# A change to a kernel

A Trainium2 kernel in Tile. Each change is traced through the code before it is run; then its result is given, and at the end why.

## The inputs

From the reference program:

~~~python
D_MODEL = 2048
BATCH = 1
SEQ = 256
DEPTH = 1
DEC_BATCH = 8
DEC_SEQ = 4
PAST_LEN = 2048
PAGE_SIZE = 128
D_MIX = 2 * D_MODEL
D_SSD = D_MIX // 2
SSD_HEAD_DIM = 64
SSD_HEADS = D_SSD // SSD_HEAD_DIM
SSD_GROUPS = 4
SSD_STATE = 128
SSD_CHUNK = 128
CONV_W = 4
CONV_DIM = D_SSD + 2 * SSD_GROUPS * SSD_STATE
D_CM = D_MIX - D_SSD
CM_GROUPS = 16
CM_GROUP_DIM = D_CM // CM_GROUPS
CM_CHUNK = 128
D_FF = -(-(8 * D_MODEL) // (3 * 256)) * 256
D_PLE = 256
D_IN = 2 * D_SSD + 2 * SSD_GROUPS * SSD_STATE + SSD_HEADS + 2 * D_CM
EPS = 1e-6
kernel_name = "hybrid_ssd_chunkmlp_decoder_step"
_first_inputs = setup_inputs
~~~

The reference program's inputs, by name, type and shape:

~~~text
x_prompt: float32 [1, 256, 2048]
x_sample: float32 [8, 4, 2048]
state_ssm: float32 [1, 8, 32, 64, 128]
state_conv: float32 [1, 8, 3, 3072]
p_prompt: float32 [1, 1, 256, 256]
p_sample: float32 [1, 8, 4, 256]
g_mix: float32 [1, 2048]
w_in: float32 [1, 2048, 9248]
conv_w: float32 [1, 4, 3072]
conv_b: float32 [1, 3072]
dt_bias: float32 [1, 32]
a_log: float32 [1, 32]
d_skip: float32 [1, 32]
g_ssd: float32 [1, 2048]
g_cm: float32 [1, 2048]
w_s: float32 [1, 16, 128, 128]
b_s: float32 [1, 16, 128]
w_out: float32 [1, 4096, 2048]
g_ffn: float32 [1, 2048]
w_gate: float32 [1, 2048, 5632]
w_up: float32 [1, 2048, 5632]
w_down: float32 [1, 5632, 2048]
g_pg: float32 [1, 2048]
w_pg: float32 [1, 2048, 2048]
w_ple: float32 [1, 256, 2048]
g_final: float32 [2048]
~~~

## The kernel

This version passes the check below. Parts that the changes do not touch are left out, as marked.

~~~python
import math
from contextlib import ExitStack
import numpy as np
import concourse.bass as bass
import concourse.tile as tile
from concourse import mybir
from concourse._compat import with_exitstack
F32 = mybir.dt.float32
F32R = mybir.dt.float32r
I32 = mybir.dt.int32
AF = mybir.ActivationFunctionType
ALU = mybir.AluOpType
PSUM = bass.MemoryType.PSUM
P = 128
# ... lines 15 to 28 stand in the diff
                o_y, o_ssmp, o_conv, o_ssms, o_v):
    nc = tc.nc
    cp = ctx.enter_context(tc.tile_pool(name="const", bufs=1))
    st = ctx.enter_context(tc.tile_pool(name="stream", bufs=3))
    sp = ctx.enter_context(tc.tile_pool(name="slabs", bufs=1))
    pa = ctx.enter_context(tc.tile_pool(name="pacc", bufs=3, space=PSUM))
    pb = ctx.enter_context(tc.tile_pool(name="pbig", bufs=5, space=PSUM))
    def slab(dt=F32, name="slab", tag="slab"):
        return sp.tile([P, NT], dt, tag=tag, name=name, bufs=SLOTS[tag])
    def big(name="pb"):
        return pb.tile([P, 512], F32, tag="pb", name=name)
    def small(shape, name, bufs=1, dt=F32):
        return cp.tile(shape, dt, tag=name, name=name, bufs=bufs)
    def r3(ap, b):
        return ap.rearrange("p (a b) -> p a b", b=b)
    def bc_in(ap, n):
        return ap.unsqueeze(2).to_broadcast([ap.shape[0], ap.shape[1], n])
    def bc_mid(ap, n):
        return ap.unsqueeze(1).to_broadcast([ap.shape[0], n, ap.shape[1]])
    def f32(ap):
        return ap.bitcast(F32)
    def rsqrt_compact(ss, n, eps, name, part=None):
        x = small([P, 3], name + "x")
        y = small([P, 3], name + "y")
        t = small([P, 3], name + "t")
        if part is None:
            nc.vector.tensor_scalar(x, ss, 1.0 / n, eps, op0=ALU.mult, op1=ALU.add)
        else:
            nc.vector.scalar_tensor_tensor(x, ss, 1.0 / n, part, op0=ALU.mult, op1=ALU.add)
        nc.vector.tensor_scalar(t.bitcast(I32), x.bitcast(I32), 1, None, op0=ALU.logical_shift_right)
        nc.vector.tensor_scalar(y.bitcast(I32), t.bitcast(I32), -1, 0x5F3759DF, op0=ALU.mult, op1=ALU.add)
        for _ in range(3):
            nc.vector.tensor_mul(t, y, y)
# ... lines 62 to 76 stand in the diff
    def bcast_tokens(r, keep_psum=False):
        ps = big()
# ... lines 79 to 86 stand in the diff
        nc.scalar.copy(o, ps[:, :NT])
        return o
    LONG = ("ah", "al")
    class SumSq:
        def __init__(self):
            self.acc = None
        def add(self, x, scratch=None):
            if self.acc is None:
                self.acc = slab(name="sacc", tag="sacc")
                nc.scalar.activation(self.acc, x, AF.Square)
# ... lines 97 to 103 stand in the diff
        else:
            hi, lo = make(F32R, "hi"), make(F32R, "lo")
        if gain is not None:
            nc.scalar.activation(hi, x, AF.Identity, scale=gain)
            nc.vector.scalar_tensor_tensor(lo, x, gain, f32(hi), op0=ALU.mult, op1=ALU.subtract)
        elif const is not None:
            nc.scalar.activation(hi, x, AF.Copy, scale=const)
            nc.vector.scalar_tensor_tensor(lo, x, const, f32(hi), op0=ALU.mult, op1=ALU.subtract)
        else:
            nc.scalar.copy(hi, x)
# ... lines 114 to 129 stand in the diff
        wh, wl = w[0][:, k * P:(k + 1) * P], w[1][:, k * P:(k + 1) * P]
# ... lines 131 to 148 stand in the diff
    dtals = small([P, 64], "dtal")
    scv = small([P, 24, 8, 3], "scv")
    cvo = small([P, 24, 9, 3], "cvo")
    ones = small([P, P], "ones")
    T1, U, ident = (csts[:, c:c + P] for c in (C_T1, C_U, C_I))
    I4 = csts[:, C_I4:C_I4 + 32]
    rmask = csts[:, C_RM:C_RM + 8]
    TsR, UsR = csts[0:32, C_TS:C_TS + P], csts[0:32, C_US:C_US + P]
    Ts, Us = TsR[:, 0:32], UsR[:, 0:32]
    bmask = csts[:, C_BM:C_BM + 256]
    def vcol(base, i):
        return vecs[:, base + i:base + i + 1]
    warm = small([P, 1], "warm")
    nc.gpsimd.memset(ones, 1.0)
# ... lines 163 to 223 stand in the diff
    dtAl = small([P, 3, 32], "dtAl", dt=F32R)
    Ur = small([P, P], "Ur", dt=F32R)
    dec = small([P, 3, 32], "dec")
# ... lines 227 to 235 stand in the diff
        nc.vector.tensor_copy(r3(df[:, NT:384], 32), bc_mid(df[:, 256:288], 3))
        pd = big("pd")
        for c in range(3):
# ... lines 239 to 246 stand in the diff
        nc.vector.reciprocal(w, w)
        nc.vector.tensor_mul(w, w, t)
        nc.vector.tensor_mul(s, w, w)
        nc.vector.tensor_scalar_mul(t, s, 1.0 / 17.0)
        for j in (15, 13, 11, 9, 7, 5, 3):
            nc.vector.scalar_tensor_tensor(t, t, 1.0 / j, s, op0=ALU.add, op1=ALU.mult)
        nc.vector.scalar_tensor_tensor(t, t, 1.0, w, op0=ALU.add, op1=ALU.mult)
        nc.vector.tensor_scalar_max(x, x, 0.0)
        nc.vector.scalar_tensor_tensor(dt, t, 2.0, x, op0=ALU.mult, op1=ALU.add)
        ea = small([P, 32], "ea")
        nc.scalar.activation(ea, dtals[:, 32:64], AF.Exp)
        nc.vector.scalar_tensor_tensor(dtA, dt, -1.0, bc_mid(ea, 3), op0=ALU.mult, op1=ALU.mult)
        nc.vector.tensor_copy(dtAh, dtA)
        nc.vector.tensor_sub(dtAl, dtA, f32(dtAh))
        nc.scalar.copy(Ur, U)
    def decay_work():
        ps = big("pdec")
        nc.tensor.matmul(ps[:, 0:64], lhsT=U, rhs=dtA[:, 0:2], start=True, stop=True)
        nc.tensor.matmul(ps[:, 64:96], lhsT=UsR, rhs=dtA[0:32, 2], start=True, stop=True)
        nc.tensor.matmul(ps[:, 96:128], lhsT=T1, rhs=dtA[:, 1], start=True, stop=True)
        nc.tensor.matmul(ps[:, 128:160], lhsT=TsR, rhs=dtA[0:32, 2], start=True, stop=True)
        nc.tensor.matmul(ps[:, 160:192], lhsT=ones, rhs=dtA[:, 1], start=True, stop=True)
        nc.scalar.activation(dec.rearrange("p a b -> p (a b)"), ps[:, 0:96], AF.Exp)
        nc.scalar.activation(Etm.rearrange("p a b -> p (a b)"), ps[:, 96:160], AF.Exp)
        nc.scalar.activation(dec1, ps[:, 160:192], AF.Exp)
    def decay_sample():
        ps = big("pdec")
        for b in range(8):
            nc.tensor.matmul(ps[:, 192 + 32 * b:224 + 32 * b], lhsT=rmask[0:32, b:b + 1].to_broadcast([32, P]),
                             rhs=dtA[0:32, 2], start=True, stop=True)
        nc.scalar.activation(decS.rearrange("p a b -> p (a b)"), ps[:, 192:448], AF.Exp)
# ... lines 278 to 305 stand in the diff
            return sd.tile(shape, dtp, tag=name, name=name, bufs=bufs)
        xs = [conv[4 * g + j] for j in range(4)]
        Bf, Cf = conv.pop(16 + g), conv.pop(20 + g)
        hs = slice(8 * g, 8 * g + 8)
# ... lines 310 to 320 stand in the diff
            nc.tensor.matmul(ps, lhsT=Ur, rhs=R[0], start=True, stop=False)
            nc.tensor.matmul(ps, lhsT=Ur, rhs=R[1], start=False, stop=True)
            M = T([P, 512], "M", 4)
            nc.scalar.activation(M, ps, AF.Exp)
            return M
        def mask(M, c):
            nc.vector.tensor_mul(r3(M, P), r3(M, P), bc_mid(cbm[:, c], 4))
        def x_tm(src, c):
            ps = big()
            for j in range(4):
                nc.tensor.transpose(cols(ps, j), src[j], ident)
# ... lines 332 to 338 stand in the diff
            for j in range(4):
                for e in range(2):
                    h = 2 * j + e
                    nc.tensor.matmul(py[64 * e:64 * e + 64, j * P:(j + 1) * P], lhsT=xd[:, h * 64:h * 64 + 64],
                                     rhs=cols(M[h // 4], h % 4), start=True, stop=yoE is None)
                if yoE is not None:
                    nc.tensor.matmul(cols(py, j), lhsT=cols(yoE, j), rhs=ident, start=False, stop=True)
            for j in range(4):
                o = cols(xs[j], c)
                nc.vector.scalar_tensor_tensor(o, o, vcol(V_DSK, 4 * g + j), cols(py, j), op0=ALU.mult, op1=ALU.add)
        def scaled(ps, e):
            o = T([P, 512], "yoE", 1)
# ... lines 351 to 372 stand in the diff
        xrep = [rep4(sd, xs[j][:, 256:288]) for j in range(4)]
        yield
        ps = big()
        for c in range(2):
            nc.tensor.matmul(cols(ps, c), lhsT=cols(Bf, c), rhs=cols(Cf, c), start=True, stop=True)
        nc.tensor.matmul(ps[0:32, 256:288], lhsT=Bf[:, 256:288], rhs=Cf[:, 256:288], start=True, stop=True)
        cbm = T([P, 2, P], "cbm")
        cbs = T([32, 32], "cbs")
        nc.vector.tensor_mul(cbm, r3(ps[:, 0:256], P), bc_mid(T1, 2))
        nc.vector.tensor_mul(cbs, ps[0:32, 256:288], Ts)
        M0 = [seg(r) for r in R0]
        ps = big()
        for c in range(2):
            nc.tensor.transpose(cols(ps, c), cols(Bf, c), ident)
        nc.tensor.transpose(cols(ps, 2), brep, ident)
        btm = T([P, 256], "btm")
# ... lines 389 to 395 stand in the diff
            mask(m, 0)
        yield
        M1 = [seg(r) for r in R1]
        xd1, xw1 = x_tm([cols(x, 1) for x in xs], 1)
        ps = big()
        nc.tensor.matmul(ps, lhsT=cols(btm, 0), rhs=xw0, start=True, stop=True)
        S = T([P, 512], "S")
        nc.scalar.copy(S, ps)
# ... lines 404 to 416 stand in the diff
        nc.gpsimd.dma_start(o_ssmp[:, 512 * g:512 * g + 512], S)
        ps = big()
        nc.tensor.matmul(ps[0:32, 0:256], lhsT=Us, rhs=Rs.rearrange("p a b -> p (a b)"), start=True, stop=True)
        Msm = T([32, 8, 32], "Msm")
# ... lines 421 to 441 stand in the diff
            for e in range(2):
                h = 2 * j + e
                nc.tensor.matmul(py[64 * e:64 * e + 64, j * 32:j * 32 + 32], lhsT=xdr[0:32, h * 64:h * 64 + 64],
                                 rhs=Msm[:, h], start=True, stop=False, tile_position=(0, 64 * e))
            nc.tensor.matmul(py[:, j * 32:j * 32 + 32], lhsT=cols(yoS, j), rhs=I4, start=False, stop=True)
        for j in range(4):
# ... lines 448 to 467 stand in the diff
        rb = bcast_tokens(r)
        for j in range(4):
            i = 4 * g + j
            y = conv.pop(i)
            nc.vector.tensor_mul(y, y, rb)
# ... lines 473 to 483 stand in the diff
    vv = {}
    ss = {}
# ... lines 486 to 493 stand in the diff
        wss = mp.tile([P, KD, 4, 4], F32, name="wss")
        w = mp.tile([P, KD, P], F32, name="wsr")
        b = mp.tile([P, KD, P], F32, name="bsr")
        nc.gpsimd.dma_start(bss, bsS)
# ... lines 498 to 504 stand in the diff
        sS = sS_box[0] = mp.tile([P, KD, 32], F32, name="sS")
        r = rstd_compact(nv.acc, 2048.0, 4.0 * EPS, "rv")
        vts = {}
        def to_tokens(g):
            v = vv.pop(g)
            ps = big()
            for c in range(2):
                nc.tensor.transpose(ps[:, c * P:(c + 1) * P], v[:, c * P:(c + 1) * P], ident)
# ... lines 513 to 525 left out
        rb = bcast_tokens(r)
        nc.vector.tensor_mul(vS, vS, bc_mid(rb[:, 256:288], KD))
        nc.gpsimd.dma_start(o_v, vS)
        v4 = vS.rearrange("p g (b t) -> p g b t", t=4)
        s4 = sS.rearrange("p g (b t) -> p g b t", t=4)
        tm = mp.tile([P, KD, 8], F32, name="tm")
# ... lines 532 to 539 stand in the diff
            to_tokens(g)
            mix(g - 1)
            to_tokens(g + 1)
            yield
        mix(KD - 2)
# ... lines 545 to 552 stand in the diff
        for _ in range(n):
            while side:
                try:
                    next(side[0])
# ... lines 557 to 634 stand in the diff
            k = i - len(us) + 1
            u_tile(k, us.pop(0))
    advance(100)
# ... lines 638 to 650 stand in the diff
    ple = []
    def embedding():
        def keep(dt, name):
            return hp.tile([P, NT], dt, tag="u", name=name, bufs=4)
        p_act = []
        for k in range(2):
            pin = hp.tile([P, NT], F32, tag="g2", name="pin", bufs=3)
# ... lines 658 to 667 stand in the diff
                        mm3(ps, w, 2 * j + k, p_act[k], k == 0, k == 1)
                    o = fp.tile([P, NT], F32, tag="ple", name="ple", bufs=16)
                    nc.scalar.copy(o, ps)
                    ple.append(o)
    ng = SumSq()
    g_act = []
    rs = None
    for half in range(2):
# ... lines 676 to 686 stand in the diff
            nc.vector.tensor_mul(G, pg, rs)
# ... lines 688 to 699 stand in the diff
                ng.add(h[:, m])
                if m == 9:
                    embedding()
# ... lines 703 to 709 stand in the diff
        if rs is None:
            rs = bcast_tokens(r)
        for k in range(m + 1 - len(wait), m + 1):
            ps = wait.pop(0)
            G = hp.tile([P, NT], F32, tag="g2", name="G", bufs=3)
            nc.vector.tensor_mul(G, ps, rs)
            nc.scalar.activation(G, G, AF.Tanh, scale=0.5)
            nc.vector.scalar_tensor_tensor(G, G, 1.0, ple[k], op0=ALU.add, op1=ALU.mult)
            nc.vector.scalar_tensor_tensor(h[:, k], G, 0.5, h[:, k], op0=ALU.mult, op1=ALU.add)
            if k < KD - 1:
                no.add(h[:, k], scratch=G)
                if k == KD - 2:
                    part = small([P, 3], "part")
# ... lines 723 to 729 stand in the diff
    nc.scalar.copy(rp, rs)
    for q in range(8):
        hq = h[:, 2 * q:2 * q + 2]
        if q % 3 == 2:
            nc.gpsimd.tensor_mul(hq, hq, bc_mid(rp, 2))
        else:
            nc.vector.tensor_mul(hq, hq, bc_mid(rs, 2))
# ... lines 737 to 747 left out
    same = (a[:, None] // 4) == (tok[None, :] // 4)
# ... lines 749 to 757 left out
def _layout(a):
# ... lines 759 to 767 left out
    wa = np.concatenate([xbc, z, _tiles(wo[:2048]), v, u, _tiles(wo[2048:]), gu,
                         _tiles(f["w_pg"][0])])
    dn = f["w_down"][0]
    wd = np.stack([_tiles(dn[:2816]), _tiles(dn[2816:])])
    wple = _tiles(f["w_ple"][0]).reshape(2, 8, P, 2, P).transpose(0, 2, 1, 3, 4).reshape(2, P, 2048)
# ... lines 773 to 776 left out
    dtal = np.broadcast_to(np.concatenate([f["dt_bias"][0], f["a_log"][0]]), (P, 64))
    h0 = f["state_ssm"][0].transpose(3, 0, 1, 2).reshape(P, 2, 4, 4, 512).transpose(3, 1, 0, 2, 4)
    ws = f["w_s"][0]
    bs = f["b_s"][0]
    out = dict(
        xT=x.T.reshape(16, P, NT).transpose(1, 0, 2), wa=wa, wd=wd, wple=wple,
        pT=p.T.reshape(2, P, NT).transpose(1, 0, 2), vec=vec, cst=_consts(),
        wdt=w_in[:, 5120:5152].reshape(16, P, 32).transpose(1, 0, 2), dtal=dtal,
        sconv=f["state_conv"][0].reshape(8, 3, 24, P).transpose(3, 2, 0, 1), h0T=h0,
# ... lines 786 to 792 left out
def kernel(**inputs):
# ... lines 794 to 798 left out
    for name in _INS:
        a = lay[name]
        arrays[f"in_{name}_dram"] = a
        args.append(nc.dram_tensor(f"in_{name}_dram", a.shape, mybir.dt.from_np(a.dtype), kind="ExternalInput").ap())
    for i, (shape, dtype) in enumerate(_OUTS):
        dt = mybir.dt.from_np(np.dtype(dtype))
        args.append(nc.dram_tensor(f"out_{i}_dram", shape, dt, kind="ExternalOutput").ap())
# ... lines 806 to 816 left out
~~~

## The check

Each version is built for the chip and then run in the instruction-level simulator with its race detector on. The run must end, and the outputs must be finite and agree with the reference within bounds. A version can fail by a data race, a semaphore race, a deadlock, NaN or inf, wrong values, a read of memory that it has not written, or a refusal by the build. The simulator fills memory that was never written with NaN and refuses most reads of bytes that still belong to an earlier tile. Tile gives a tile its slot at its first write; tiles of one tag take their slots in the order in which the code first writes them, while other ready work may be reordered; a deadlock over slots is found when the kernel is built.

## Change 1, to the kernel above

~~~diff
--- before.py
+++ after.py
@@ -15,14 +15,16 @@
 NT = 288
 KD = 16
 EPS = 1e-6
-SLOTS = dict(ah=16, al=16, slab=34, rs=2, sacc=2, ta=2, td=2)
+AHEAD = 120
+SLOTS = dict(ah=16, al=16, slab=36, rs=1, sacc=2, ta=3, td=2)
 GELU_A = math.sqrt(0.044715)
 GELU_B = math.sqrt(2.0 / math.pi)
 V_MIX, V_FFN, V_PG, V_FIN, V_SSD, V_CM, V_DSK, V_CB, V_CW = 0, 16, 32, 48, 64, 80, 96, 112, 136
 NVEC = 232
 C_T1, C_U, C_I, C_I4, C_RM, C_TS, C_US, C_BM = 0, 128, 256, 384, 416, 424, 552, 680
 NCST = 936
-QUANTA = ((0, 2), (2, 4), (4, 8), (8, 12), (12, 16))
+NCV = 315
+NCO = NCV - 3
 @with_exitstack
 def hybrid_step(ctx: ExitStack, tc: tile.TileContext, xT, wa, wd, wple, pT, vec, cst, wdt, dtal,
                 sconv, h0T, wsT, wsS, bsP, bsS,
@@ -62,15 +64,16 @@
             nc.vector.scalar_tensor_tensor(t, t, -0.5, x, op0=ALU.mult, op1=ALU.mult)
             nc.vector.scalar_tensor_tensor(y, t, 1.5, y, op0=ALU.add, op1=ALU.mult)
         return y
-    def rep4(pool, ap, eng=None):
-        r = pool.tile([P, P], F32, tag="rep4", name="rep4", bufs=2 if pool is cp else 5)
-        (eng or nc.gpsimd).tensor_copy(r3(r, 32), bc_mid(ap, 4))
+    def rep4(pool, ap):
+        r = pool.tile([P, P], F32, tag="rep4", name="rep4", bufs=5)
+        nc.scalar.copy(r3(r, 32), bc_mid(ap, 4))
         return r
+    def sum_tokens(ps, acc, first=True, last=True):
+        for c, t in enumerate((0, P, NT - P)):
+            nc.tensor.matmul(ps[:, c:c + 1], lhsT=acc[:, t:t + P], rhs=ones[:, 0:1], start=first, stop=last)
     def sum_compact(acc):
         ps = big()
-        for c in range(3):
-            lhs = acc[:, c * P:(c + 1) * P] if c < 2 else rep4(cp, acc[:, 256:288], nc.vector)
-            nc.tensor.matmul(ps[:, c:c + 1], lhsT=lhs, rhs=ones[:, 0:1], start=True, stop=True)
+        sum_tokens(ps, acc)
         return ps[:, 0:3]
     def rstd_compact(acc, n, eps, name, part=None):
         return rsqrt_compact(sum_compact(acc), n, eps, name, part)
@@ -79,8 +82,8 @@
         for c in range(2):
             nc.tensor.matmul(ps[:, c * P:(c + 1) * P], lhsT=r[:, c:c + 1].to_broadcast([P, P]),
                              rhs=ident, start=True, stop=True)
-        nc.tensor.matmul(ps[:, 256:288], lhsT=r[0:32, 2:3].to_broadcast([32, P]),
-                         rhs=ident[0:32, 0:32], start=True, stop=True)
+        nc.tensor.matmul(ps[:, 256:288], lhsT=r[:, 2:3].to_broadcast([P, P]),
+                         rhs=ident[:, 96:128], start=True, stop=True)
         if keep_psum:
             return ps[:, :NT]
         o = slab(name="rs", tag="rs")
@@ -97,7 +100,7 @@
                 return
             s = scratch if scratch is not None else slab(name="sq", tag="ta")
             nc.scalar.activation(s, x, AF.Square)
-            nc.gpsimd.tensor_add(self.acc, self.acc, s)
+            nc.vector.tensor_add(self.acc, self.acc, s)
     def split(x, gain=None, const=None, make=None, tags=("slab", "slab")):
         if make is None:
             hi, lo = slab(F32R, "hi", tags[0]), slab(F32R, "lo", tags[1])
@@ -114,16 +117,17 @@
             nc.vector.tensor_sub(lo, x, f32(hi))
         return hi, lo
     def load(src, k):
-        raw = st.tile([P, 2048], F32, tag="raw", name="raw")
+        raw = st.tile([P, 1024], F32, tag="raw", name="raw", bufs=4)
         nc.sync.dma_start(raw[:, :k * P], src.rearrange("p k m -> p (k m)"))
         return raw
-    def split_w(raw, k0, n):
+    def split_w(raw, n):
         w_hi = st.tile([P, 1024], F32R, tag="whi", name="whi")
         w_lo = st.tile([P, 1024], F32R, tag="wlo", name="wlo")
         a, b = w_hi[:, :n * P], w_lo[:, :n * P]
-        r = raw[:, k0 * P:(k0 + n) * P]
-        nc.scalar.copy(a, r)
-        nc.vector.tensor_sub(b, r, f32(a))
+        r = raw[:, :n * P]
+        with tc.high_priority(offset=AHEAD):
+            nc.scalar.copy(a, r)
+            nc.vector.tensor_sub(b, r, f32(a))
         return w_hi, w_lo
     def mm3(ps, w, k, act, first, last):
         hi, lo = act
@@ -131,18 +135,14 @@
         nc.tensor.matmul(ps, lhsT=wh, rhs=hi, start=first, stop=False)
         nc.tensor.matmul(ps, lhsT=wh, rhs=lo, start=False, stop=False)
         nc.tensor.matmul(ps, lhsT=wl, rhs=hi, start=False, stop=last)
-    def mtile(srcs, acts, loaded=None, ps=None):
-        ps = pa.tile([P, NT], F32, tag="acc", name="acc") if ps is None else ps
-        total, at = len(acts), 0
-        for src in srcs:
-            k = src.shape[1]
-            raw = loaded.pop(0) if loaded else load(src, k)
-            for k0 in range(0, k, 8) if k > 11 else ((0, 6) if k > 8 else (0,)):
-                n = min(8, k - k0) if k > 11 else ((6, k - 6)[k0 > 0] if k > 8 else k)
-                w = split_w(raw, k0, n)
-                for i in range(n):
-                    mm3(ps, w, i, acts[at], at == 0, at == total - 1)
-                    at += 1
+    def mtile(src, acts):
+        ps = pa.tile([P, NT], F32, tag="acc", name="acc")
+        total = len(acts)
+        for k0 in range(0, total, 8):
+            n = min(8, total - k0)
+            w = split_w(load(src[:, k0:k0 + n], n), n)
+            for i in range(n):
+                mm3(ps, w, i, acts[k0 + i], k0 + i == 0, k0 + i == total - 1)
         return ps
     vecs = small([P, NVEC], "vec")
     csts = small([P, NCST], "cst")
@@ -163,61 +163,45 @@
     nc.scalar.activation(warm, ones[:, 0:1], AF.Exp)
     start = tc.tile_pool(name="start", bufs=1)
     s0 = start.__enter__()
-    xin = [s0.tile([P, 4, NT], F32, name=f"xin{q}") for q in range(4)]
+    xin = [s0.tile([P, 2, NT], F32, name=f"xin{q}") for q in range(8)]
     wdts = s0.tile([P, KD, 32], F32, name="wdts")
     gw = s0.tile([P, KD, 32], F32, name="gw")
     cwh = small([P, 120], "cwh")
     wu = big("warm")
     for _ in range(14):
         nc.tensor.matmul(wu[:, 0:P], lhsT=ones, rhs=ones, start=True, stop=True)
+    for q in range(8):
+        (nc.scalar if q % 2 else nc.sync).dma_start(xin[q], xT[:, 2 * q:2 * q + 2])
     nc.sync.dma_start(vecs, vec)
-    first = []
-    for k0, k1 in QUANTA:
-        n = k1 - k0
-        nc.sync.dma_start(xin[k0 // 4][:, k0 % 4:k0 % 4 + n], xT[:, k0:k1])
-        if k0 == 12:
-            raw = s0.tile([P, 1024], F32, name="rawl")
-        elif k0 % 4 == 0:
-            raw = st.tile([P, 2048], F32, tag="raw", name="raw")
-        at = 256 * (k0 % 4)
-        nc.sync.dma_start(raw[:, at:at + 256 * n].rearrange("p (m k) -> p m k", m=2),
-                          wa[0:2, :, k0:k1].rearrange("m p k j -> p m (k j)"))
-        first.append(raw[:, at:at + 256 * n])
-        if k0 == 0:
-            nc.sync.dma_start(wdts, wdt)
-    w2 = load(wa[2], KD)
-    nc.sync.dma_start(csts, cst)
-    nc.sync.dma_start(dtals, dtal)
-    nc.sync.dma_start(scv, sconv)
-    xk = [xin[k // 4][:, k % 4] for k in range(KD)]
+    nc.scalar.dma_start(csts, cst)
+    first = {(m, 0): load(wa[m, :, 0:8], 8) for m in range(3)}
+    nc.scalar.dma_start(wdts, wdt)
+    nc.scalar.dma_start(dtals, dtal)
+    nc.scalar.dma_start(scv, sconv)
+    pss = big("pss")
+    for q in range(8):
+        sq = s0.tile([P, 2, NT], F32, tag="sq", name="sq", bufs=4)
+        nc.scalar.activation(sq, xin[q], AF.Square)
+        for j in range(2):
+            sum_tokens(pss, sq[:, j], first=q + j == 0, last=q + j == 8)
+    halves = {at: split_w(raw, 8) for at, raw in first.items()}
+    nc.vector.tensor_mul(gw, wdts, bc_in(vecs[:, V_MIX:V_MIX + 16], 32))
+    rs0 = bcast_tokens(rsqrt_compact(pss[:, 0:3], 2048.0, EPS, "rm"), keep_psum=True)
     n_act = []
-    ps01 = [big("ps01")[:, 0:NT] for _ in range(2)]
+    ps01 = [big("ps01")[:, 0:NT] for _ in range(2)] + [pa.tile([P, NT], F32, tag="acc", name="acc")]
     pdt = big("pdt")
-    for (k0, k1), raw in zip(QUANTA, first):
-        n = k1 - k0
-        n_act += [split(xk[k], gain=vcol(V_MIX, k), tags=LONG) for k in range(k0, k1)]
-        w = split_w(raw, 0, 2 * n)
-        for m in range(2):
-            for k in range(n):
-                mm3(ps01[m], w, n * m + k, n_act[k0 + k], k0 + k == 0, k0 + k == KD - 1)
-        if k0 == 0:
-            nc.vector.tensor_mul(gw, wdts, bc_in(vecs[:, V_MIX:V_MIX + 16], 32))
-        for k in range(k0, k1):
-            nc.tensor.matmul(pdt[32 * (k % 4):32 * (k % 4) + 32, 0:NT], lhsT=gw[:, k], rhs=xk[k],
+    for q in range(8):
+        nc.vector.tensor_mul(xin[q], xin[q], bc_mid(rs0, 2))
+        for k in (2 * q, 2 * q + 1):
+            xk = xin[q][:, k % 2]
+            n_act.append(split(xk, gain=vcol(V_MIX, k), tags=LONG))
+            for m in range(3):
+                if (m, k // 8) not in halves:
+                    halves[m, 1] = split_w(load(wa[m, :, 8:16], 8), 8)
+                mm3(ps01[m], halves[m, k // 8], k % 8, n_act[k], k == 0, k == KD - 1)
+            nc.tensor.matmul(pdt[32 * (k % 4):32 * (k % 4) + 32, 0:NT], lhsT=gw[:, k], rhs=xk,
                              start=k < 4, stop=k >= 12, tile_position=(0, 32 * (k % 4)))
     nc.vector.tensor_scalar_mul(cwh, vecs[:, V_CB:V_CB + 120], 0.5)
-    def x_sumsq():
-        sq = [s0.tile([P, 4, NT], F32, name=f"sq{q}") for q in range(4)]
-        for q in range(4):
-            nc.gpsimd.tensor_mul(sq[q], xin[q], xin[q])
-            if q == 1:
-                nc.gpsimd.tensor_add(sq[0], sq[0], sq[1])
-        a = sq[0]
-        for q in (2, 3):
-            nc.vector.tensor_add(a, a, sq[q])
-        nc.vector.tensor_add(a[:, 0:2], a[:, 0:2], a[:, 2:4])
-        nc.vector.tensor_add(a[:, 0], a[:, 0], a[:, 1])
-        return a[:, 0]
     dt = small([P, 3, 32], "dt")
     dtA = small([P, 3, 32], "dtA")
     dtAh = small([P, 3, 32], "dtAh", dt=F32R)
@@ -227,9 +211,6 @@
     Etm = small([P, 2, 32], "Etm")
     dec1 = small([P, 32], "dec1")
     decS = small([P, 8, 32], "decS")
-    rs_box = {}
-    def norm_work():
-        rs_box["r"] = rstd_compact(x_sumsq(), 2048.0, EPS, "rm")
     def dt_work():
         df = s0.tile([P, 384], F32, name="dtf")
         nc.scalar.copy(df[:, 0:NT], pdt[:, 0:NT])
@@ -239,8 +220,7 @@
             nc.tensor.matmul(pd[:, 32 * c:32 * c + 32], lhsT=df[:, c * P:(c + 1) * P], rhs=I4, start=True, stop=True)
         x, t, w, s = (small([P, 3, 32], "dtw" + n) for n in "xtws")
         for c in range(3):
-            nc.vector.scalar_tensor_tensor(x[:, c], pd[:, 32 * c:32 * c + 32], rs_box["r"][:, c:c + 1],
-                                           dtals[:, 0:32], op0=ALU.mult, op1=ALU.add)
+            nc.vector.tensor_add(x[:, c], pd[:, 32 * c:32 * c + 32], dtals[:, 0:32])
         nc.vector.scalar_tensor_tensor(t, x, -1.0, x, op0=ALU.mult, op1=ALU.max)
         nc.scalar.activation(t, t, AF.Exp, scale=-1.0)
         nc.vector.tensor_scalar_add(w, t, 2.0)
@@ -278,28 +258,28 @@
     sd_box = {}
     ssd_done = set()
     conv = {}
+    def samples(ap):
+        return ap[:, 259:NCV].rearrange("p (b t) -> p b t", t=7)[:, :, 0:4]
     def conv_tile(i, ps):
-        rs = rs_box["rs"]
-        cb = st.tile([P, 315], F32, tag="cbuf", name="cbuf", bufs=2)
-        pr, sa = cb[:, 0:259], cb[:, 259:315].rearrange("p (b t) -> p b t", t=7)
-        nc.gpsimd.memset(pr[:, 0:3], 0.0)
-        nc.gpsimd.tensor_copy(sa[:, :, 0:3], scv[:, i])
-        nc.vector.tensor_mul(pr[:, 3:259], ps[:, 0:256], rs[:, 0:256])
-        nc.vector.tensor_mul(sa[:, :, 3:7], r3(ps[:, 256:288], 4), r3(rs[:, 256:288], 4))
-        nc.gpsimd.tensor_copy(cvo[:, i, 0], pr[:, 256:259])
-        nc.gpsimd.tensor_copy(cvo[:, i, 1:9], sa[:, :, 4:7])
-        a, t = slab(name="cva"), slab(name="cvt", tag="ta")
-        asm = r3(a[:, 256:288], 4)
+        sd = sd_box["pool"]
+        cb, a, t = (sd.tile([P, NCV], F32, tag=n, name=n, bufs=b) for n, b in (("cbuf", 3), ("cva", 2), ("cvt", 2)))
+        nc.gpsimd.memset(cb[:, 0:3], 0.0)
+        nc.scalar.copy(cb[:, 259:NCV].rearrange("p (b t) -> p b t", t=7)[:, :, 0:3], scv[:, i])
+        new = cb[:, 259:NCV].rearrange("p (b t) -> p b t", t=7)[:, :, 3:7]
+        nc.scalar.copy(cb[:, 3:259], ps[:, 0:256])
+        nc.scalar.copy(new, r3(ps[:, 256:288], 4))
+        ao, to = a[:, 0:NCO], t[:, 0:NCO]
+        o = slab(name="cvo")
         wt = [cwh[:, 24 + 4 * i + j:25 + 4 * i + j] for j in range(4)]
-        nc.scalar.activation(a[:, 0:256], pr[:, 0:256], AF.Identity, scale=wt[0], bias=cwh[:, i:i + 1])
-        nc.gpsimd.tensor_scalar(asm, sa[:, :, 0:4], wt[0], cwh[:, i:i + 1], op0=ALU.mult, op1=ALU.add)
+        nc.scalar.activation(ao, cb[:, 0:NCO], AF.Identity, scale=wt[0], bias=cwh[:, i:i + 1])
         for j in range(1, 4):
-            nc.vector.scalar_tensor_tensor(a[:, 0:256], pr[:, j:j + 256], wt[j], a[:, 0:256],
-                                           op0=ALU.mult, op1=ALU.add)
-            nc.vector.scalar_tensor_tensor(asm, sa[:, :, j:j + 4], wt[j], asm, op0=ALU.mult, op1=ALU.add)
-        nc.scalar.activation(t, a, AF.Tanh)
-        nc.vector.scalar_tensor_tensor(a, t, 1.0, a, op0=ALU.add, op1=ALU.mult)
-        conv[i] = a
+            nc.vector.scalar_tensor_tensor(ao, cb[:, j:j + NCO], wt[j], ao, op0=ALU.mult, op1=ALU.add)
+        nc.scalar.activation(to, ao, AF.Tanh)
+        nc.vector.scalar_tensor_tensor(o[:, 0:256], t[:, 0:256], 1.0, a[:, 0:256], op0=ALU.add, op1=ALU.mult)
+        nc.vector.scalar_tensor_tensor(r3(o[:, 256:288], 4), samples(t), 1.0, samples(a), op0=ALU.add, op1=ALU.mult)
+        nc.scalar.copy(cvo[:, i, 0], cb[:, 256:259])
+        nc.scalar.copy(cvo[:, i, 1:9], new[:, :, 1:4])
+        conv[i] = o
     def ssd_group(g):
         sd = sd_box["pool"]
         def T(shape, name, bufs=1, dtp=F32):
@@ -310,11 +290,11 @@
         def cols(ap, c):
             return ap[:, c * P:(c + 1) * P]
         def make_R(c, hb):
-            rh, rl = T([P, 512], "Rh", 2, F32R), T([P, 512], "Rl", 1, F32R)
+            rh, rl = T([P, 512], "Rh", 1, F32R), T([P, 512], "Rl", 1, F32R)
             k = 8 * g + 4 * hb
-            nc.gpsimd.tensor_mul(r3(rh, P), bc_mid(T1, 4), bc_in(f32(dtAh[:, c, k:k + 4]), P))
-            for i in range(4):
-                nc.scalar.activation(cols(rl, i), T1, AF.Identity, scale=f32(dtAl[:, c, k + i:k + i + 1]))
+            for r, d in ((rh, dtAh), (rl, dtAl)):
+                for i in range(4):
+                    nc.scalar.activation(cols(r, i), T1, AF.Identity, scale=f32(d[:, c, k + i:k + i + 1]))
             return rh, rl
         def seg(R):
             ps = big()
@@ -332,7 +312,9 @@
             xd = T([P, 512], "xdt", 3)
             nc.vector.tensor_mul(r3(xd, 64), r3(ps, 64), bc_in(dt[:, c, hs], 64))
             xw = T([P, 512], "xw", 2)
-            nc.gpsimd.tensor_mul(r3(xw, 64), r3(xd, 64), bc_in(dec[:, c, hs], 64))
+            for h in range(8):
+                nc.scalar.activation(xw[:, 64 * h:64 * h + 64], xd[:, 64 * h:64 * h + 64], AF.Identity,
+                                     scale=dec[:, c, 8 * g + h:8 * g + h + 1])
             return xd, xw
         def y_chunk(c, xd, M, yoE):
             py = big()
@@ -351,22 +333,22 @@
             nc.vector.tensor_mul(r3(o, 64), r3(ps, 64), bc_in(Etm[:, e, hs], 64))
             return o
         def new_states(q):
-            for i in range(4):
-                b = 4 * q + i
-                bm = T([P, P], "bm", 4, F32R)
+            for i in range(2):
+                b = 2 * q + i
+                bm = T([P, P], "bm", 2, F32R)
                 nc.scalar.activation(bm, f32(bst), AF.Identity, scale=rmask[:, b:b + 1])
                 ps = big()
                 nc.tensor.matmul(ps, lhsT=bm, rhs=xst, start=True, stop=True)
                 nc.vector.tensor_add(h0[q][:, i], h0[q][:, i], ps)
-            nc.gpsimd.dma_start(o_ssms[g, q], h0[q])
+            nc.gpsimd.dma_start(o_ssms[g, q // 2, :, 2 * (q % 2):2 * (q % 2) + 2], h0[q])
         def decay_h0(q):
-            for i in range(4):
+            for i in range(2):
                 hh = h0[q][:, i]
-                nc.gpsimd.tensor_mul(r3(hh, 64), r3(hh, 64), bc_in(decS[:, 4 * q + i, hs], 64))
+                nc.vector.tensor_mul(r3(hh, 64), r3(hh, 64), bc_in(decS[:, 2 * q + i, hs], 64))
         h0 = []
-        for q in range(2):
-            t = T([P, 4, 512], "h0", 2)
-            nc.gpsimd.dma_start(t, h0T[g, q])
+        for q in range(4):
+            t = T([P, 2, 512], "h0", 4)
+            nc.gpsimd.dma_start(t, h0T[g, q // 2, :, 2 * (q % 2):2 * (q % 2) + 2])
             h0.append(t)
         brep = rep4(sd, Bf[:, 256:288])
         R0 = [make_R(0, hb) for hb in range(2)]
@@ -389,7 +371,8 @@
         nc.scalar.copy(btm, ps[:, 0:256])
         bst = T([P, P], "bst", dtp=F32R)
         nc.scalar.copy(bst, ps[:, 256:384])
-        nc.vector.tensor_sub(bst[64:128], ps[64:128, 256:384], f32(bst[64:128]))
+        for q in (32, 96):
+            nc.vector.tensor_sub(bst[q:q + 32], ps[q:q + 32, 256:384], f32(bst[q:q + 32]))
         xd0, xw0 = x_tm([cols(x, 0) for x in xs], 0)
         R1 = [make_R(1, hb) for hb in range(2)]
         for m in M0:
@@ -404,13 +387,13 @@
         for m in M1:
             mask(m, 1)
         Rs = T([32, 8, 32], "Rs")
-        nc.gpsimd.tensor_mul(Rs, bc_mid(Ts, 8), bc_in(dtA[0:32, 2, hs], 32))
+        nc.vector.tensor_mul(Rs, bc_mid(Ts, 8), bc_in(dtA[0:32, 2, hs], 32))
         yield
         y_chunk(0, xd0, M0, None)
         ps = big()
         nc.tensor.matmul(ps, lhsT=cols(Cf, 1), rhs=S, start=True, stop=True)
         yoE = scaled(ps, 0)
-        nc.gpsimd.tensor_mul(r3(S, 64), r3(S, 64), bc_in(dec1[:, hs], 64))
+        nc.vector.tensor_mul(r3(S, 64), r3(S, 64), bc_in(dec1[:, hs], 64))
         ps = big()
         nc.tensor.matmul(ps, lhsT=cols(btm, 1), rhs=xw1, start=True, stop=True)
         nc.vector.tensor_add(S, S, ps)
@@ -421,21 +404,21 @@
         nc.scalar.activation(Msm.rearrange("p a b -> p (a b)"), ps[0:32, 0:256], AF.Exp)
         xdr, xwr = x_tm(xrep, 2)
         Cb = T([P, 8, 32], "Cb")
-        nc.gpsimd.tensor_mul(Cb, bc_mid(Cf[:, 256:288], 8), bmask.rearrange("p (a b) -> p a b", b=32))
-        nc.gpsimd.tensor_mul(Msm, Msm, bc_mid(cbs, 8))
+        nc.vector.tensor_mul(Cb, bc_mid(Cf[:, 256:288], 8), bmask.rearrange("p (a b) -> p a b", b=32))
+        nc.vector.tensor_mul(Msm, Msm, bc_mid(cbs, 8))
         yield
         y_chunk(1, xd1, M1, yoE)
         po = big()
         for b in (0, 2, 4, 6, 1, 3, 5, 7):
             q = 32 * (b // 2)
-            nc.tensor.matmul(po[q:q + 32, :], lhsT=Cb[:, b], rhs=h0[b // 4][:, b % 4], start=b % 2 == 0,
+            nc.tensor.matmul(po[q:q + 32, :], lhsT=Cb[:, b], rhs=h0[b // 2][:, b % 2], start=b % 2 == 0,
                              stop=b % 2 == 1, tile_position=(0, q))
         yoS = scaled(po, 1)
         xst = T([P, 512], "xst", dtp=F32R)
         nc.scalar.copy(xst, xwr)
-        for q in (32, 96):
-            nc.gpsimd.tensor_sub(xst[q:q + 32], xwr[q:q + 32], f32(xst[q:q + 32]))
-        decay_h0(0)
+        nc.vector.tensor_sub(xst[64:128], xwr[64:128], f32(xst[64:128]))
+        for q in range(4):
+            decay_h0(q)
         yield
         py = big()
         for j in range(4):
@@ -448,20 +431,21 @@
             o = xs[j][:, 256:288]
             nc.vector.scalar_tensor_tensor(o, o, vcol(V_DSK, 4 * g + j), py[:, j * 32:j * 32 + 32],
                                            op0=ALU.mult, op1=ALU.add)
-        new_states(0)
-        decay_h0(1)
-        yield
-        new_states(1)
         ssd_done.add(g)
+        for q in range(4):
+            new_states(q)
+            if q % 2:
+                yield
     ycat = [None] * 32
-    def z_tile(i, ps, grp):
-        zr, t = slab(name="zr", tag="td"), slab(name="zt", tag="ta")
-        nc.vector.tensor_mul(zr, ps, rs_box["rs"])
-        nc.scalar.activation(t, zr, AF.Tanh, scale=0.5)
-        nc.vector.scalar_tensor_tensor(zr, t, 1.0, zr, op0=ALU.add, op1=ALU.mult)
+    def z_tile(ps):
+        zr, t = slab(name="zr"), slab(name="zt", tag="ta")
+        nc.scalar.activation(t, ps, AF.Tanh, scale=0.5)
+        nc.vector.scalar_tensor_tensor(zr, t, 1.0, ps, op0=ALU.add, op1=ALU.mult)
+        return zr
+    def y_gate(i, zr, grp):
         y = conv[i]
-        nc.gpsimd.tensor_mul(y, y, zr)
-        grp.add(y, scratch=t)
+        nc.vector.tensor_mul(y, y, zr)
+        grp.add(y, scratch=zr)
     def y_norm_a(g, grp):
         return g, rstd_compact(grp.acc, 512.0, 4.0 * EPS, "rg")
     def y_norm_b(g, r):
@@ -473,11 +457,10 @@
             ycat[i] = split(y, gain=vcol(V_SSD, i))
     def gelu2(ps, v):
         t = slab(name="gt", tag="ta")
-        nc.vector.tensor_mul(v, ps, rs_box["rs"])
-        nc.scalar.activation(t, v, AF.Square, scale=GELU_A)
-        nc.vector.scalar_tensor_tensor(t, t, 1.0, v, op0=ALU.add, op1=ALU.mult)
+        nc.scalar.activation(t, ps, AF.Square, scale=GELU_A)
+        nc.vector.scalar_tensor_tensor(t, t, 1.0, ps, op0=ALU.add, op1=ALU.mult)
         nc.scalar.activation(t, t, AF.Tanh, scale=GELU_B)
-        nc.vector.scalar_tensor_tensor(v, t, 1.0, v, op0=ALU.add, op1=ALU.mult)
+        nc.vector.scalar_tensor_tensor(v, t, 1.0, ps, op0=ALU.add, op1=ALU.mult)
         return v, t
     vS_box = [None]
     sS_box = [None]
@@ -486,8 +469,8 @@
     def v_tile(i, ps, nv):
         v, t = gelu2(ps, slab(name="ge"))
         nv.add(v, scratch=t)
-        nc.gpsimd.tensor_scalar_mul(vS_box[0][:, i], v[:, 256:288], vcol(V_CM, i))
-        nc.gpsimd.tensor_scalar_mul(v[:, 0:256], v[:, 0:256], vcol(V_CM, i))
+        nc.scalar.activation(vS_box[0][:, i], v[:, 256:288], AF.Identity, scale=vcol(V_CM, i))
+        nc.scalar.activation(v[:, 0:256], v[:, 0:256], AF.Identity, scale=vcol(V_CM, i))
         vv[i] = v
     def spatial_weights(mp):
         bss = mp.tile([P, KD, 4], F32, name="bss")
@@ -498,7 +481,7 @@
         nc.gpsimd.dma_start(wss, wsS)
         nc.gpsimd.dma_start(w, wsT)
         nc.gpsimd.dma_start(b.rearrange("p a b -> p (a b)"), bsP[0:1].partition_broadcast(P))
-        nc.gpsimd.tensor_mul(w, w, bc_mid(T1, KD))
+        nc.vector.tensor_mul(w, w, bc_mid(T1, KD))
         return bss, wss, w, b
     def spatial(nv, mp, bss, wss, w, b):
         vS = vS_box[0]
@@ -532,8 +515,8 @@
         for t in range(4):
             o = s4[:, :, :, t]
             for s_ in range(t + 1):
-                nc.gpsimd.tensor_mul(tm, v4[:, :, :, s_], bc_in(wss[:, :, t, s_], 8))
-                nc.gpsimd.tensor_add(o, tm, o if s_ else bc_in(bss[:, :, t], 8))
+                nc.vector.tensor_mul(tm, v4[:, :, :, s_], bc_in(wss[:, :, t, s_], 8))
+                nc.vector.tensor_add(o, tm, o if s_ else bc_in(bss[:, :, t], 8))
         yield
         for g in range(2, KD, 2):
             mix(g - 2)
@@ -545,8 +528,8 @@
         mix(KD - 1)
     def u_tile(i, u):
         s = ss.pop(i)
-        nc.gpsimd.tensor_copy(s[:, 256:288], sS_box[0][:, i])
-        nc.gpsimd.tensor_mul(u, u, s)
+        nc.vector.tensor_mul(u[:, 0:256], u[:, 0:256], s[:, 0:256])
+        nc.vector.tensor_mul(u[:, 256:288], u[:, 256:288], sS_box[0][:, i])
         ycat[16 + i] = split(u, const=0.5)
     side = []
     def advance(n=1):
@@ -557,78 +540,72 @@
                     break
                 except StopIteration:
                     side.pop(0)
-    order = []
-    for g in range(4):
-        order += [16 + g, 20 + g] + list(range(4 * g, 4 * g + 4))
-    wait = []
-    for m, i in enumerate(order):
-        ps = ps01[m] if m < 2 else mtile([wa[m]], n_act, [w2] if m == 2 else None, big()[:, 0:NT] if m == 2 else None)
-        if m == 0:
-            norm_work()
-        if m == 2:
-            rs_box["rs"] = bcast_tokens(rs_box["r"])
-        wait.append((i, ps))
-        if m >= 2:
-            for t in wait:
-                conv_tile(*t)
-            wait = []
-        if m == 2:
-            dt_work()
-            start.__exit__(None, None, None)
-            sd_pool = tc.tile_pool(name="ssd", bufs=1)
-            sd_box["pool"] = sd_pool.__enter__()
-        if m == 3:
-            decay_work()
-        if m == 4:
-            decay_sample()
-        if i < 16 and i % 4 == 3:
-            side.append(ssd_group(i // 4))
-        advance(1)
-    nc.gpsimd.dma_start(o_conv, cvo)
-    pend = None
-    for g in range(4):
+    hp_box, mid_box = {}, []
+    def mlp_pools():
+        sd_pool.__exit__(None, None, None)
+        hp = ctx.enter_context(tc.tile_pool(name="hp", bufs=1))
+        h = hp.tile([P, KD, NT], F32, name="h")
+        mlp = tc.tile_pool(name="mlp", bufs=1)
+        mp = mlp.__enter__()
+        for q in range(4):
+            nc.gpsimd.dma_start(h[:, 4 * q:4 * q + 4], xT[:, 4 * q:4 * q + 4])
+        return hp, h, mlp, mp, spatial_weights(mp)
+    def gate_group(g, zs):
         grp = SumSq()
         for j in range(4):
-            i = 4 * g + j
-            ps = mtile([wa[24 + i]], n_act)
+            y_gate(4 * g + j, zs[j], grp)
+        yield
+        mid = y_norm_a(g, grp)
+        yield
+        y_norm_b(*mid)
+    at = 0
+    for g in range(4):
+        tiles = [16 + g, 20 + g] + list(range(4 * g, 4 * g + 4))
+        zs = []
+        for j, i in enumerate(tiles):
+            ps = ps01[at] if at < 3 else mtile(wa[at], n_act)
+            if at == 0:
+                dt_work()
+                start.__exit__(None, None, None)
+                sd_pool = tc.tile_pool(name="ssd", bufs=1)
+                sd_box["pool"] = sd_pool.__enter__()
+                decay_work()
+                decay_sample()
+            at += 1
+            conv_tile(i, ps)
             advance(1)
-            while g not in ssd_done:
+            if g and j in (1, 2, 4, 5):
+                zs.append(z_tile(mtile(wa[24 + 4 * (g - 1) + len(zs)], n_act)))
                 advance(1)
-            z_tile(i, ps, grp)
-            if j == 1 and pend:
-                mid = y_norm_a(*pend)
-            if j == 2 and pend:
-                y_norm_b(*mid)
-            if j == 0 and g == 3:
-                advance(100)
-                sd_pool.__exit__(None, None, None)
-                hp = ctx.enter_context(tc.tile_pool(name="hp", bufs=1))
-                h = hp.tile([P, KD, NT], F32, name="h")
-                mlp_pool = tc.tile_pool(name="mlp", bufs=1)
-                mp = mlp_pool.__enter__()
-                vS_box[0] = mp.tile([P, KD, 32], F32, name="vS")
-                for q in range(4):
-                    nc.gpsimd.dma_start(h[:, 4 * q:4 * q + 4], xT[:, 4 * q:4 * q + 4])
-                sw = spatial_weights(mp)
-        pend = (g, grp)
+        if g:
+            side.append(gate_group(g - 1, zs))
+        side.append(ssd_group(g))
+    nc.gpsimd.dma_start(o_conv, cvo)
+    zs = []
+    for j in range(4):
+        zs.append(z_tile(mtile(wa[36 + j], n_act)))
+        advance(2)
     nv = SumSq()
-    for i in range(2):
-        ps = mtile([wa[56 + i]], n_act)
-        if i == 0:
-            mid = y_norm_a(*pend)
-        else:
-            y_norm_b(*mid)
-        v_tile(i, ps, nv)
+    vS_box[0] = small([P, KD, 32], "vS")
+    side.append(gate_group(3, zs))
+    nvt = 0
+    while side or nvt < 2:
+        v_tile(nvt, mtile(wa[56 + nvt], n_act), nv)
+        nvt += 1
+        advance(1)
+        if 3 in ssd_done and not hp_box and not any(x.__name__ == "ssd_group" for x in side):
+            hp_box["pools"] = mlp_pools()
+    hp, h, mlp_pool, mp, sw = hp_box["pools"]
     for m in range(KD):
-        ps = mtile([wa[40 + m]], ycat[:16])
+        ps = mtile(wa[40 + m], ycat[:16])
         nc.vector.tensor_add(h[:, m], h[:, m], ps)
-    for i in range(2, KD):
-        ps = mtile([wa[56 + i]], n_act)
+    for i in range(nvt, KD):
+        ps = mtile(wa[56 + i], n_act)
         v_tile(i, ps, nv)
     side.append(spatial(nv, mp, *sw))
     us = []
     for i in range(KD):
-        ps = mtile([wa[72 + i]], n_act)
+        ps = mtile(wa[72 + i], n_act)
         us.append(gelu2(ps, hp.tile([P, NT], F32, tag="u", name="u", bufs=4))[0])
         advance(1)
         while us and ss and i - len(us) + 1 in ss:
@@ -638,13 +615,13 @@
     for k in range(KD - len(us), KD):
         u_tile(k, us.pop(0))
     mlp_pool.__exit__(None, None, None)
-    fp = ctx.enter_context(tc.tile_pool(name="ffn", bufs=10))
+    fp = ctx.enter_context(tc.tile_pool(name="ffn", bufs=8))
     def extra(dt, name):
         return fp.tile([P, NT], dt, tag="extra", name=name)
     nf = SumSq()
     f_act = []
     for m in range(KD):
-        ps = mtile([wa[88 + m]], ycat[16:])
+        ps = mtile(wa[88 + m], ycat[16:])
         nc.vector.tensor_add(h[:, m], h[:, m], ps)
         f_act.append(split(h[:, m], gain=vcol(V_FFN, m), tags=LONG))
         nf.add(h[:, m])
@@ -658,10 +635,10 @@
             nc.gpsimd.dma_start(pin, pT[:, k])
             p_act.append(split(pin, make=keep))
         for q in range(2):
-            raw = st.tile([P, 2048], F32, tag="raw", name="raw")
-            nc.sync.dma_start(raw, wple[q])
             for c in range(2):
-                w = split_w(raw, 8 * c, 8)
+                raw = st.tile([P, 1024], F32, tag="raw", name="raw", bufs=4)
+                nc.sync.dma_start(raw, wple[q, :, 1024 * c:1024 * c + 1024])
+                w = split_w(raw, 8)
                 for j in range(4):
                     ps = big()[:, 0:NT]
                     for k in range(2):
@@ -676,11 +653,11 @@
         hid = []
         for m in range(22):
             mm = 22 * half + m
-            pg = mtile([wa[104 + 2 * mm]], f_act)
+            pg = mtile(wa[104 + 2 * mm], f_act)
             pu = None
             if rs is None:
                 r = rstd_compact(nf.acc, 2048.0, EPS, "rf")
-                pu = mtile([wa[105 + 2 * mm]], f_act)
+                pu = mtile(wa[105 + 2 * mm], f_act)
                 rs = bcast_tokens(r)
             G = hp.tile([P, NT], F32, tag="g2", name="G", bufs=3)
             t, u = slab(name="Gt", tag="ta"), slab(name="Up", tag="td")
@@ -688,12 +665,12 @@
             nc.scalar.activation(t, G, AF.Tanh, scale=0.5)
             nc.vector.scalar_tensor_tensor(G, t, 1.0, G, op0=ALU.add, op1=ALU.mult)
             if pu is None:
-                pu = mtile([wa[105 + 2 * mm]], f_act)
+                pu = mtile(wa[105 + 2 * mm], f_act)
             nc.vector.scalar_tensor_tensor(u, pu, 0.5, rs, op0=ALU.mult, op1=ALU.mult)
-            nc.gpsimd.tensor_mul(u, u, G)
-            hid.append(split(u, make=extra if m >= 17 else None))
+            nc.vector.tensor_mul(u, u, G)
+            hid.append(split(u, make=extra if m >= 18 else None))
         for m in range(KD):
-            ps = mtile([wd[half, m, :, 0:11], wd[half, m, :, 11:22]], hid)
+            ps = mtile(wd[half, m], hid)
             nc.vector.tensor_add(h[:, m], h[:, m], ps)
             if half == 1:
                 g_act.append(split(h[:, m], gain=vcol(V_PG, m), tags=LONG))
@@ -703,7 +680,7 @@
     no = SumSq()
     wait, rs = [], None
     for m in range(KD):
-        wait.append(mtile([wa[192 + m]], g_act))
+        wait.append(mtile(wa[192 + m], g_act))
         if m == 0:
             r = rstd_compact(ng.acc, 2048.0, EPS, "rp")
             continue
@@ -723,7 +700,7 @@
                     nc.vector.tensor_scalar(part, sum_compact(no.acc), 1.0 / 2048.0, EPS, op0=ALU.mult, op1=ALU.add)
             else:
                 nc.scalar.activation(G, h[:, k], AF.Square)
-            nc.gpsimd.tensor_scalar_mul(h[:, k], h[:, k], vcol(V_FIN, k))
+            nc.scalar.activation(h[:, k], h[:, k], AF.Identity, scale=vcol(V_FIN, k))
     r = rstd_compact(G, 2048.0, EPS, "ro", part)
     rs = bcast_tokens(r, keep_psum=True)
     rp = slab(name="rsb", tag="rs")
~~~

### Trace

1. Hunks in diff order.
- Constants: `slab` 34→36, `rs` 2→1, `ta` 2→3. `AHEAD`, `NCV=315` and `NCO=312` are added.
- `rep4` moves to ScalarE. `sum_tokens` is new, with columns 0, 1, 2 of one PSUM tile from acc offsets 0, 128, 160. `bcast_tokens` reads `r[:, 2:3]` against `ident[:, 96:128]`. `SumSq` adds on VectorE.
- `load`/`split_w`/`mtile`: raw is 1024 columns × 4 buffers, and `split_w` runs at high priority.
- Start: 8 `xin` pairs, squares accumulated in `pss`, x scaled by `rs0`, three first tiles (2 pb, 1 pa). The later rs multiplies are gone.
- `conv_tile` uses ssd-pool buffers `cbuf` 3, `cva` 2, `cvt` 2 and one output slab.
- `ssd_group`: `Rh` 1, `bm` 2, four `h0` pieces, GpSimd ops moved, quadrant splits for bst/xst changed.
- `z_tile` keeps `zr` in tag slab; `y_gate`, `gate_group` and `mlp_pools` are new. The driver loops are rewritten, and the number of v tiles before the `wa[40+m]` loop is now dynamic (`nvt`).
- FFN: `ffn` bufs 10→8, `extra` from m≥18, one `mtile` per `wd[half, m]`. The final scale moves to ScalarE.

2. Token sums and broadcast. Column 2 uses tokens 160..287, so samples 256..287 land on partitions 96..127. `ident[:, 96:128]` picks r[96+n], giving token 256+n. The index is right. `part` and `"ro"` pass through the same layout consistently.

3. Flags of the `pss` accumulation: `sum_tokens(pss, sq[:, j], first=q + j == 0, last=q + j == 8)`. `first` holds only at q=0, j=0 and `last` only at q=7, j=1. At the first trip three matmuls with start=True hit columns 0, 1, 2 of one bank over all four quadrants. The Trainium skill (PSUM page) says a starting matmul clears the written bits of the whole 2 KiB bank in the quadrants it writes. After the third start only column 2's bit is set. At q=0, j=1, column 0 has start=False with its bit clear, so it overwrites and loses the k=0 square; column 1 does the same. Column 2 accumulates properly. Later trips add normally, since start=False clears nothing. Tokens 0..255 therefore get 15 of 16 tile sums, and `rs0` is about 3% high there. On a chip that is a finite wrong value, reaching `o_conv` directly. `sum_compact` uses first and last both True, so it is unaffected.

4. Start-up slots. The pb order is warm, pss, rs0, ps01 a, ps01 b, pdt: six tiles over five slots. warm ends with its matmuls, so pdt can reuse it, and `pd` reuses pss after `rsqrt_compact`. `raw` gets 3 first loads, then 3 second-half loads at q=4, with 4 slots. whi/wlo have 3 slots: the halves at k<8 are last read by q=3's matmuls, and the second halves come after, one per m. All three are freed before `halves[0, 1]` needs one, except m=1 and m=2's, which are also done at k=7. No cycle.

5. Convolution. `cb` has 259 prompt columns, then 8×7 sample columns, 315 in all. Outputs span 312 columns; `samples` views `ap[:, 259:NCV]` and takes t 0..3, reaching at most 259+49+3=311, inside the 312 written. The 3 memset, 256 copied and 24+32 sample columns cover the whole `cb`. The view is 56 wide and only its last three columns lie outside `ao`, unread.

6. Space. Slabs +2304, raw −8192, stream cbuf about −2560, const rep4 −1024, vS +2048; ssd +8960 −2048 −1024. The net in the ssd phase is negative. `extra` for m=18..21 needs 8 tiles, and `ffn` has 8. `hid` 0..17 needs 36 slabs, exactly the new count, with u in tag td.

7. The side queue, by hand. `ssd_group` yields 7 times: after xrep, after mask 0, after Rs, after Cb/Msm, after decay, and twice in the new_states loop. `gate_group` yields 2 times. A finished generator falls through to the next in the same advance.
- g=1: 10 advances over [S0], which finishes on the 8th.
- g=2: [G0, S1]. Advances 1 and 2 are G0, the 3rd ends G0 and runs S1's first step, the 9th is S1's seventh yield, the 10th ends it. g=3 is the same with [G1, S2].
- Last z loop: 4×2=8 advances over [G2, S3], ending at S3's sixth yield. Then G3 is appended.
- While loop: v0, S3 yield 7. v1, S3 ends and G3 gates; `mlp_pools` runs. v2, G3 `y_norm_a`. v3, G3 ends with `y_norm_b`. So nvt=4.

8. Does tag `slab` hold this? `v_tile` takes `slab(name="ge")` and keeps it in `vv[i]`. `y_norm_b` calls `split(y, gain=vcol(V_SSD, i))` with default tags, so hi and lo are both slabs. On entering `y_norm_b(3)`: ycat 0..11 hold 24, y12..y15 hold 4, v0..v3 hold 4, which is 32. The zr slabs were freed by `y_gate`.
- i=12: hi, lo bring 34; y12 freed, 33.
- i=13: peak 35, then 34.
- i=14: peak 36, then 35.
- i=15: hi makes 36, and `scalar_tensor_tensor(lo, x, gain, f32(hi)...)` needs a 37th while it still reads y15.
SLOTS gives 36. The old code met this with only v0 written: 30+1+2+1=34, exactly its 34.

9. Can any of the 36 be freed first? hi/lo of ycat 0..14 are read by all sixteen `mtile(wa[40 + m], ycat[:16])`, each of which also needs ycat[15] to finish; m=15 in particular waits on the accumulators before it. y15 and hi15 wait for lo15 itself. v0..v3 are read by `to_tokens` transposes in `spatial`. Could those be hoisted? Their destination is a `big()` tile, and the pb tile of `rstd_compact(nv.acc, ...)` must be first written before it. That needs the acc of v15, whose slab is first written after lo15. Moving v3 after lo15 is excluded too, because slab first writes follow code order. The cycle closes on every schedule.

10. Remaining places. `rs`=1: each rb is released by its multiplies before the next broadcast, and the final one stays in PSUM with only `rp` in the slot. bst/xst: old parts subtract at 64..127 and at 32/96, and the new roles are swapped between B and x. The replicas are (Bh,xh), (Bl,xh), (Bh,xl), (Bl,xl), so the sum is complete. The start address and quadrant of each operand match.

11. Weighing. Two faults stand: the slab cycle at lo15 (37 needed, 36 given), certain and found while building, and the cleared written bits in `pss`, which on a chip would give wrong values, and only if a run were reached. The slab deadlock is met first. The forecast is that the build reports a deadlock over the slab slots.

Verdict before the run: it deadlocks (chance of passing: 3 in 100).

### Result

The version deadlocked.

~~~text
DeadlockException: Deadlock detected!
Tile lo_4941 (needed by I-4943, InstTensorScalarPtr from kernel.py::111) is waiting for a slot of tag 'slab' of pool 'slabs' (bufs=36); all of that tag's slots are held by cvo_3883, ge_4621, ge_4714, ge_4818, ge_4908, hi_2103, hi_2108, hi_2113, hi_2118, hi_3171, hi_3176, hi_3181, hi_3186, hi_4149, hi_4154, hi_4159, hi_4164, hi_4925, hi_4930, hi_4935, hi_4940, lo_2104, lo_2109, lo_2114, lo_2119, lo_3172, lo_3177, lo_3182, lo_3187, lo_4150, lo_4155, lo_4160, lo_4165, lo_4926, lo_4931, lo_4936.
Tile whi_5133 (needed by I-5135, InstTensorCopy from kernel.py::129) is waiting for a slot of tag 'whi' (without tag= or offset=, a tile's tag is its name) of pool 'stream' (bufs=3); all of that tag's slots are held by whi_4977, whi_5039, whi_5101.
Tile raw_5255 (needed by I-5256, InstDMACopy from kernel.py::121) is waiting for a slot of tag 'raw' (without tag= or offset=, a tile's tag is its name) of pool 'stream' (bufs=4); all of that tag's slots are held by raw_5131, raw_5161, raw_5193, raw_5223.
If the tiles on a line above must be live at the same time, raise bufs= for their tag or give some of them another tag.
  line 783, in kernel: with tile.TileContext(nc, schedule_with_timeline_sim=True) as tc:
~~~

## Trying a fix

Steps 8 and 9 found it: `lo_4941` is the 37th slab beside `cvo_3883`, four `ge`, 16 `hi` and 15 `lo`, against bufs=36. Finishing `gate_group(3)` after two `v_tile` calls removes two `ge` without enlarging SLOTS. Step 3's lost squares in `pss` are mended too.

~~~diff
--- before.py
+++ after.py
@@ -180,9 +180,13 @@
     nc.scalar.dma_start(scv, sconv)
     pss = big("pss")
+    sqs = []
     for q in range(8):
-        sq = s0.tile([P, 2, NT], F32, tag="sq", name="sq", bufs=4)
+        sq = s0.tile([P, 2, NT], F32, tag="sq", name="sq", bufs=8)
         nc.scalar.activation(sq, xin[q], AF.Square)
-        for j in range(2):
-            sum_tokens(pss, sq[:, j], first=q + j == 0, last=q + j == 8)
+        sqs.append(sq)
+    for c, t in enumerate((0, P, NT - P)):
+        for k in range(KD):
+            nc.tensor.matmul(pss[:, c:c + 1], lhsT=sqs[k // 2][:, k % 2, t:t + P], rhs=ones[:, 0:1],
+                             start=k == 0, stop=k == KD - 1)
     halves = {at: split_w(raw, 8) for at, raw in first.items()}
     nc.vector.tensor_mul(gw, wdts, bc_in(vecs[:, V_MIX:V_MIX + 16], 32))
@@ -593,5 +597,5 @@
         v_tile(nvt, mtile(wa[56 + nvt], n_act), nv)
         nvt += 1
-        advance(1)
+        advance(2)
         if 3 in ssd_done and not hp_box and not any(x.__name__ == "ssd_group" for x in side):
             hp_box["pools"] = mlp_pools()
~~~

Two advances per v tile end S3 beside v0 and G3 beside v1, so nvt=2 and lo15 is the 35th slab of 36. Each `pss` column now finishes before the next start clears the bits. Eight `sq` buffers add 9216 bytes per partition, bringing them to the old squares' 18432, so space should hold. Left are the unprinted lines and a value or race fault that the deadlock hid. Chance of passing: 75 in 100.

The patched version passed the check.

The pass agrees with the count by hand, though it prints none: nvt=2, and lo15 is the 35th slab of 36. The tag is still full later, when `hid` 0..17 takes all 36. Both hunks ran together, so neither is proven alone, and nothing ran on a chip. The patch cures the deadlock. It gives up two v tiles computed while group 3 drains, and the accumulation of all three columns of `pss` pair by pair: column 0 still takes the squares as they come, but all eight are held, and columns 1 and 2 follow it.

## Why change 1 failed

Tiles that must be live together need a slot each; the deadlock message says so. The source that an instruction still reads counts too. Before the change the driver called `y_norm_b` ahead of the second `v_tile`, so only v0 stood beside the ycat splits.

The second fault has its own rule. By the PSUM page of the Trainium skill, a starting matmul clears the written bits of its whole bank in the quadrants it writes, so a sum still open in another column loses what it holds. Before the change `sum_compact` closed each column with one matmul, and nothing was left to lose.

On a chip. The build stops while the instructions are being ordered, so no program exists and nothing reaches a chip.

On a chip. The build stops while the instructions are being ordered, so no program exists and nothing reaches a chip.

The trace in hindsight. Steps 7, 8 and 9 decided it: nvt=4, then 32 live slabs growing to a 37th at the last `lo`, with no holder that can be freed first. The message and the passing run bear them out.

Step 3 named a second fault, in `pss`. The build stopped before any run could show it, and no version was run with only the slab fault mended, so the code and the rule support it, not a result. The patched version does not have it: each column runs all sixteen matmuls before the next column starts.

To carry over. When a reordered driver loop writes long-lived tiles while a generator queue drains, step the queue by hand and count all live tiles of the shared tag at each allocation, including any source in that tag that the allocating instruction still reads.
